# A change to a kernel

A Trainium2 kernel in raw Bass. Each change is traced through the code before it is run; then its result is given, and at the end why.

## The inputs

From the reference program:

~~~python
D_MODEL = 1024
BATCH = 1
SEQ = 1024
DEPTH = 1
DEC_BATCH = 1
DEC_SEQ = 64
PAST_LEN = 512
CHUNK = 64
D_CONV = 1024
CONV_W = 3
N_HEADS = 16
N_KV_HEADS = 4
HEAD_DIM = 64
GQA_GROUP = N_HEADS // N_KV_HEADS
WINDOW = 128
WINDOW_CHUNKS = WINDOW // CHUNK
ROPE_THETA = 10000.0
ATTN_SCALE = HEAD_DIM ** -0.5
N_EXPERTS = 64
TOP_K = 8
N_EXPERT_GROUPS = 8
TOPK_GROUPS = 4
D_EXPERT = 256
D_SHARED = 256
ROUTED_SCALE = 2.5
DISPATCH_BLOCK = 128
EPS = 1e-6
Q_DIM = N_HEADS * HEAD_DIM
KV_DIM = N_KV_HEADS * HEAD_DIM
SPLITS = (D_CONV, D_CONV, D_CONV, Q_DIM, KV_DIM, KV_DIM, D_MODEL, D_MODEL)
D_IN = sum(SPLITS)
kernel_name = 'hybrid_stream_conv_swa_moe_step'
_drawn_inputs = setup_inputs
def setup_inputs(seed: int = 0) -> dict:
    key = jax.random.key(seed)
    ks = jax.random.split(key, 24)
    def nrm(k, shape, s):
        return jax.random.normal(k, shape, jnp.float32) * s
    L = DEPTH
    return {
        'x_prompt': nrm(ks[0], (BATCH, SEQ, D_MODEL), 1.0),
        'x_sample': nrm(ks[1], (DEC_BATCH, DEC_SEQ, D_MODEL), 1.0),
        'cache_k': nrm(ks[2], (L, DEC_BATCH, WINDOW, N_KV_HEADS, HEAD_DIM), 1.0),
        'cache_v': nrm(ks[3], (L, DEC_BATCH, WINDOW, N_KV_HEADS, HEAD_DIM), 1.0),
        'state_conv': nrm(ks[4], (L, DEC_BATCH, CONV_W - 1, D_CONV), 1.0),
        'c_prompt': nrm(ks[5], (BATCH, D_MODEL), 1.0),
        'c_sample': nrm(ks[6], (DEC_BATCH, D_MODEL), 1.0),
        'w_ada': nrm(ks[7], (L, D_MODEL, 6 * D_MODEL), 0.5 * D_MODEL ** -0.5),
        'b_ada': nrm(ks[8], (L, 6 * D_MODEL), 0.02),
        'w_in': nrm(ks[9], (L, D_MODEL, D_IN), D_MODEL ** -0.5),
        'w_conv': nrm(ks[10], (L, CONV_W, D_CONV), CONV_W ** -0.5),
        'w_conv_out': nrm(ks[11], (L, D_CONV, D_MODEL), D_CONV ** -0.5),
        'w_attn_o': nrm(ks[12], (L, Q_DIM, D_MODEL), Q_DIM ** -0.5),
        'attn_sinks': nrm(ks[13], (L, N_HEADS), 0.5),
        'w_mix_out': nrm(ks[14], (L, D_MODEL, D_MODEL), D_MODEL ** -0.5),
        'w_router': nrm(ks[15], (L, D_MODEL, N_EXPERTS), D_MODEL ** -0.5),
        'router_bias': nrm(ks[16], (L, N_EXPERTS), 0.01),
        'w_exp_gate': nrm(ks[17], (L, N_EXPERTS, D_MODEL, D_EXPERT), D_MODEL ** -0.5),
        'w_exp_up': nrm(ks[18], (L, N_EXPERTS, D_MODEL, D_EXPERT), D_MODEL ** -0.5),
        'w_exp_down': nrm(ks[19], (L, N_EXPERTS, D_EXPERT, D_MODEL), D_EXPERT ** -0.5),
        'w_sh_gate': nrm(ks[20], (L, D_MODEL, D_SHARED), D_MODEL ** -0.5),
        'w_sh_up': nrm(ks[21], (L, D_MODEL, D_SHARED), D_MODEL ** -0.5),
        'w_sh_down': nrm(ks[22], (L, D_SHARED, D_MODEL), D_SHARED ** -0.5),
        'final_gain': 1.0 + nrm(ks[23], (D_MODEL,), 0.02),
    }
def setup_inputs(seed=0):
    import zlib
    import numpy as np
    out = dict(_drawn_inputs(seed))
    spreads = {}
    factors = {'attn_sinks': 8.0, 'final_gain': 2.904}
    for name, (base, spread) in spreads.items():
        noise = np.random.default_rng([zlib.crc32(name.encode()), seed]).standard_normal(out[name].shape)
        drawn = base * np.exp(spread * noise) if base else spread * noise
        out[name] = __import__('jax').numpy.asarray(drawn.astype(out[name].dtype))
    for name, factor in factors.items():
        out[name] = (out[name] * factor).astype(out[name].dtype)
    return out
~~~

## The kernel

This version passes the check below. Parts that the changes do not touch are left out, as marked.

~~~python
import numpy as np
import concourse.bass as bass
from concourse import mybir
from contextlib import ExitStack
F32 = mybir.dt.float32
F32R = mybir.dt.float32r
BF16 = mybir.dt.bfloat16
I32 = mybir.dt.int32
ALU = mybir.AluOpType
ACT = mybir.ActivationFunctionType
AX = mybir.AxisListType
P = 128
D = 1024
KT = D // P
# ... lines 15 to 19 left out
CHUNK = 64
WINDOW = 128
NQ, NKV, HD = 16, 4, 64
# ... lines 23 to 36 left out
NCOL = NBP
# ... lines 38 to 83 left out
class Program:
    def __init__(self, nc, I, O):
        self.nc, self.I, self.O = nc, I, O
# ... lines 87 to 89 left out
    def link_of(self, eng, name):
        if name not in self.links:
            self.links[name] = Link(eng, self.kept_sem(f"chain_{name}"))
# ... lines 93 to 98 left out
    def kept_sem(self, name):
        return self.top.enter_context(self.nc.semaphore(name))
# ... lines 101 to 107 left out
    def sb(self, name, shape, dt=F32):
        cm = self.nc.sbuf_tensor(name, shape, dt)
        t = cm.__enter__()
        self.live[name] = cm
        return t
# ... lines 113 to 120 left out
    def load_ahead(self, sp, src, cols, sem):
        sp.dma_start(self.w_ahead[:, :, :], src[:, cols].rearrange("(k p) n -> p k n", p=P)).then_inc(sem, 16)
    def free(self, *names):
        for n in names:
            self.live.pop(n).__exit__(None, None, None)
    def build(self):
        nc = self.nc
        self.live = {}
        with self.top:
# ... lines 130 to 132 left out
            self.mod_rows = nc.dram_tensor("mod_rows", (96, P), F32, kind="Internal").ap()
# ... lines 134 to 136 left out
            self.loaded_con = self.kept_sem("loaded_con")
            self.stored = self.kept_sem("stored")
            self.n_stored = 0
            self.place_w = self.sb("place_w", [P, NCOL])
            self.place_x = self.sb("place_x", [P, NCOL], I32)
            self.blk_ord = self.sb("blk_ord", [1, NBP], I32)
            self.blk_split = self.sb("blk_split", [1, NBP], I32)
            self.ord_e = self.sb("ord_e", [1, NE], I32)
            self.blk_e = self.sb("blk_e", [1, NBP], I32)
            self.n_pairs = self.sb("n_pairs", [1, 1], I32)
            SHARED = DSH // P * (TOK + D)
            self.cv_split = self.alias("cv_split", [P, 8, D], F32R)[:, 2:8, :]
# ... lines 149 to 154 stand in the diff
            self.wqkv = early_late[:, 0:2 * KT * 512].rearrange("p (b k n) -> p b k n", b=2, k=KT)
            self.oT = early_late[:, 0:KT * TOK].rearrange("p (k n) -> p k n", k=KT)
            self.mix_room = early_late[:, SHARED:NT * D]
            self.cv_room = early_late[:, :]
            self.h_lo, self.hT = self.both("hT", [P, KT, TOK])
            self.oT_hi, self.cT = self.both("third", [P, KT, TOK])
            self.qT = self.cT[:, :, :].rearrange("p k n -> p (k n)").rearrange("p (n h q) -> p n h q", n=17, q=CHUNK)
            self.cT_lo, self.h2T = self.oT_hi, self.cT
            self.h_hi, self.mix_w = self.both("fourth", [P, KT, TOK])
            self.w_ahead = self.sb("w_ahead", [P, KT, P])
# ... lines 165 to 168 left out
            self.end_stage()
            self.attention()
# ... lines 171 to 176 stand in the diff
            self.conv_branch()
            self.end_stage()
            self.branch("cv", C_GC, "w_conv_out", self.cT, self.cT_hi, self.cT_lo)
# ... lines 180 to 186 stand in the diff
            self.free("shared_again")
            self.combine()
            self.end_stage()
    def x_rows(self, t):
        return self.I["x_prompt"][0, t * P:(t + 1) * P, :] if t < NT - 1 else self.I["x_sample"][0]
    def front(self):
        nc, I = self.nc, self.I
        S = self.sem
        c_loaded, b_loaded, m_zeroed = S("c_loaded"), S("b_ada_loaded"), S("mrow_zeroed")
        w_ring = [S(f"w_ada_slot{i}") for i in range(4)]
        c_sig, c_silu, ada_step, row_done, mod_t, mod_col, mod_stored = map(
            S, ("c_sig", "c_silu", "ada_step", "ada_row", "mod_t", "mod_col", "mod_stored"))
# ... lines 199 to 204 stand in the diff
        w_ada = I["w_ada"][0].rearrange("(p k) n -> k p n", k=KT)
        hT, mod = self.hT, self.modcol
# ... lines 207 to 209 left out
        with ExitStack() as st:
# ... lines 211 to 222 left out
            tcos, tsin = (self.w_ahead[:, 4 * i:4 * i + 4, :].rearrange("p k n -> p (k n)") for i in range(2))
# ... lines 224 to 233 left out
            NSTEP = 3 * KT
            LATER = range(3, 11)
            with nc.Block() as block:
                @block.sync
                def _(sp):
                    self.clear_old(sp)
                    def step(s):
                        rnd, k = divmod(s, KT)
                        if s >= 4:
                            sp.wait_ge(ada_step, s - 3)
                        sp.dma_start(ring[:, s % 4, :], w_ada[k][:, rnd * 2048:(rnd + 1) * 2048]).then_inc(w_ring[s % 4], 16)
# ... lines 245 to 247 left out
                    for g, c in enumerate(("c_prompt", "c_sample")):
                        sp.dma_start(c_ld[:, g, :], I[c][0].rearrange("(p k) -> p k", k=KT)).then_inc(c_loaded, 16)
# ... lines 250 to 262 stand in the diff
                    O = self.O
                    keep = WINDOW - DEC
                    for o, c in (("sample_k", "cache_k"), ("sample_v", "cache_v")):
                        sp.dma_start(O[o][0, 0, 0:keep].rearrange("w h d -> w (h d)"),
                                     I[c][0, 0, DEC:WINDOW].rearrange("w h d -> w (h d)")).then_inc(self.stored, 16)
                    sp.wait_ge(row_done, 3)
                    rows = self.mod_rows.rearrange("(g r c j) p -> c g r (j p)", g=2, r=3, c=4)
                    for c in range(4):
                        sp.dma_start(rows[c], mrow[32 * c:32 * c + 2, :, :]).then_inc(mod_stored, 16)
                    sp.wait_ge(kst, 2)
                    sp.wait_ge(vst, 2)
                    for g, (ok, ov) in enumerate((("prompt_k", "prompt_v"), ("sample_k", "sample_v"))):
                        a, b = (0, P) if g == 0 else (keep, WINDOW)
                        sp.dma_start(O[ok][0, 0, a:b].rearrange("w h d -> w (h d)"), kkeep[0:b - a, g, :]).then_inc(self.stored, 16)
                        sp.dma_start(O[ov][0, 0, a:b].rearrange("w h d -> w (h d)"), vkeep[0:b - a, g, :]).then_inc(self.stored, 16)
                    self.n_stored += 6
                    sp.wait_ge(self.stored, 16 * self.n_stored)
                    sp.wait_ge(kc, 48)
                    sp.wait_ge(mod_stored, 64)
                @block.gpsimd
# ... lines 283 to 288 stand in the diff
                @block.tensor
                def _(pe):
                    def step(s):
                        rnd, k = divmod(s, KT)
                        pe.wait_ge(w_ring[s % 4], 16 * (s // 4 + 1))
                        if rnd and k == 0:
                            pe.wait_ge(row_done, rnd)
                        for c in range(4):
                            last = pe.matmul(pm[32 * c:32 * c + 32, :], cT[:, k, :], ring[:, s % 4, c * 512:(c + 1) * 512],
                                             start=(k == 0), stop=(k == KT - 1))
                        last.then_inc(ada_step, 1)
# ... lines 300 to 319 left out
                    for s in range(KT):
                        step(s)
# ... lines 322 to 357 left out
                def _(dve):
                    link = self.link_of(dve, "dve")
                    def norm(t):
                        R = rows_of(t)
                        dve.wait_ge(sq, t + 1)
                        dve.tensor_scalar(m[:R, t:t + 1], ss[:R, t:t + 1], 1.0 / D, EPS, ALU.mult, ALU.add).then_inc(ms, 1)
# ... lines 364 to 367 left out
                        dve.tensor_scalar(xn[:R, t % 2, :], x[:R, t % 3, :], ri[:R, t:t + 1], None,
                                          ALU.mult).then_inc(xn_ready, 1)
# ... lines 370 to 378 left out
                    def row(rnd):
                        dve.wait_ge(ada_step, (rnd + 1) * KT)
                        dve.scalar_tensor_tensor(mrow[:, rnd, :], pm[:, :], one[:, rnd:rnd + 1], mrow[:, rnd, :],
                                                 ALU.add, ALU.add).then_inc(row_done, 1)
                    def rope(u):
# ... lines 384 to 390 left out
                        src, tc, ts = halves(pp[u % 2]), halves(tcos), halves(tsin)
# ... lines 392 to 398 left out
                        for half, sign in enumerate((ALU.subtract, ALU.add)):
# ... lines 400 to 402 left out
                            else:
                                dst = rot[:R, u % 2, :].rearrange("p (h w s d) -> p h w s d", w=2, s=2, d=HALF)[:, :, :, half, :]
                                a, b = (v[:, :, half, :].unsqueeze(2).to_broadcast([R, nh, 2, HALF]) for v in (tc, ts))
# ... lines 406 to 418 left out
                    dve.tensor_tensor(cT[:, :, 0:2].rearrange("p k g -> p g k"), c_ld[:, :, :], c_sg[:, :, :],
                                      ALU.mult).then_inc(c_silu, 1)
# ... lines 421 to 433 left out
                    for u in range(NU):
# ... lines 435 to 437 left out
                        if u + 4 < NT:
                            norm(u + 4)
# ... lines 440 to 445 stand in the diff
                    bias = I["b_ada"][0].rearrange("(r c n) -> c r n", r=3, c=4)
                    for c in range(4):
                        act.dma_start(mrow[32 * c:32 * c + 2, :, :], bias[c].partition_broadcast(2)).then_inc(b_loaded, 16)
                    act.dma_start(self.con[:, :], I["con"]).then_inc(self.loaded_con, 16)
# ... lines 450 to 459 left out
                    def evac(t):
# ... lines 461 to 463 left out
                        for k in range(4):
                            last = act.activation(hT[:, k, t * P:t * P + R], npt[:, 0, k * P:k * P + R],
# ... lines 466 to 468 left out
                    def values(u):
# ... lines 470 to 475 left out
                        if t < NT - 1:
                            act.copy(V2[:, 2 * t, :], v)
                            if t:
                                act.copy(V2[CHUNK:P, 2 * t - 1, :], v[0:CHUNK])
                            last = act.copy(V2[0:CHUNK, 2 * t + 1, :], v[CHUNK:P])
                        else:
                            last = act.copy(V2[0:CHUNK, 18, :], v)
                        last.then_inc(v_ev, 1)
                    def heads(u):
# ... lines 485 to 487 left out
                        if cb < 2:
                            for c in range(R // CHUNK):
                                last = act.copy(qT[:, 2 * t + c, cb * 4:cb * 4 + 4, :], pt[u % 2][:, :, c * CHUNK:(c + 1) * CHUNK])
# ... lines 491 to 509 left out
                    heads(NU - 1)
                    act.wait_ge(q_t, NU + 1)
                    act.copy(kT[:, :, SEQ:SEQ + WINDOW], pt[NU % 2][:, :, :]).then_inc(q_ev, 1)
# ... lines 513 to 520 stand in the diff
        hT, hs = self.hT, (self.h_hi, self.h_lo)
        kT, qT, V2, oT = self.kT, self.qT, self.V2, self.oT
        units = [(n, hf) for n in range(17) for hf in range(2)]
        def keys(n):
            if n == 16:
                return SEQ, WINDOW, DEC, 16, 18
            if n == 0:
                return 0, CHUNK, 0, 0, None
            if n == 1:
                return 0, P, 0, 0, None
            return (n - 2) * CHUNK, P, CHUNK, n - 2, n
# ... lines 532 to 540 stand in the diff
            es = sb("at_es", [P, 2, 4])
            rs = sb("at_rs", [P, 2, 4])
            z = sb("at_z", [P, 2, 4])
# ... lines 544 to 546 left out
            pt2 = sb("at_pt2", [CHUNK, 2, 512])
            sc = [ps(f"at_s{i}", [P, 2, 512]) for i in range(2)]
            p1 = ps("at_p1", [P, 512])
            p2 = ps("at_p2", [CHUNK, 512])
            po = [ps(f"at_po{i}", [P, 512]) for i in range(2)]
            with nc.Block() as block:
# ... lines 553 to 561 stand in the diff
                        pool.tensor_copy(hs[0][:, k, :], hT[:, k, :]).then_inc(h_hi_done, 1)
                @block.tensor
                def _(pe):
                    def scores(u):
                        n, hf = units[u]
                        ks, a, b, _, _ = keys(n)
                        if u >= 2:
                            pe.wait_ge(sexp, u - 1)
                        for i in (0, 2, 1, 3):
                            half, g = slice(i // 2 * HD, i // 2 * HD + HD), hf * 2 + i % 2
                            last = pe.matmul(sc[u % 2][:, i // 2, (i % 2) * 192:(i % 2) * 192 + a + b],
                                             qT[half, n, 2 * g:2 * g + 2, :], kT[half, g, ks:ks + a + b],
                                             start=True, stop=True)
                        last.then_inc(sc_done, 1)
                    def transposes(u):
                        n, hf = units[u]
                        _, a, b, _, _ = keys(n)
                        pe.wait_ge(pn, u + 1)
                        if u:
                            pe.wait_ge(ev, u)
# ... lines 582 to 586 left out
                        last.then_inc(t1d, 1)
                    def values(u):
                        n, hf = units[u]
                        _, a, b, va, vb = keys(n)
                        pe.wait_ge(ev, u + 1)
                        if u >= 2:
                            pe.wait_ge(oev, u - 1)
                        for g in range(2):
                            kv = (hf * 2 + g) * HD
                            for at, keys_n, w in ((va, a, pt1), (vb, b, pt2)):
                                for half in range(2 if keys_n else 0):
                                    i = half * 2 + g
                                    last = pe.matmul(po[u % 2][half * HD:half * HD + HD, g * P:g * P + P], V2[0:keys_n, at, kv:kv + HD],
                                                     w[0:keys_n, u % 2, i * P:(i + 1) * P], start=(w is pt1), stop=(w is pt2 or b == 0))
                        last.then_inc(od, 1)
# ... lines 602 to 607 left out
                            values(u - 1)
                        transposes(u)
                    values(len(units) - 1)
# ... lines 611 to 623 stand in the diff
                        b2 = u % 2
                        dve.wait_ge(sc_done, u + 1)
                        v = sc[b2][:, :, 0:384].rearrange("p b (a k) -> p b a k", a=2)[:, :, :, 0:a + b]
                        link(dve.tensor_reduce(m[:, b2, :].rearrange("p (b a) -> p b a", b=2), v, AX.X, ALU.max))
                        link(dve.scalar_tensor_tensor(nm[:, b2, :], m[:, b2, :], -SCALE, nsink[:, hf * 4:hf * 4 + 4], ALU.mult, ALU.min))
                        dve.tensor_tensor(ds_[:, b2, :], sink[:, hf * 4:hf * 4 + 4], nm[:, b2, :], ALU.add).then_inc(mx, 1)
                    def tail(u):
# ... lines 631 to 633 left out
                        dve.wait_ge(sexp, u + 1)
                        link(dve.tensor_tensor(z[:, b2, :], rs[:, b2, :], es[:, b2, :], ALU.add))
                        link(dve.reciprocal(rz[:, b2, :], z[:, b2, :]))
                        dve.tensor_tensor(pr[:, b2, :, 0:a + b], pr[:, b2, :, 0:a + b],
                                          rz[:, b2, :].unsqueeze(2).to_broadcast([P, 4, a + b]), ALU.mult).then_inc(pn, 1)
                    def split_h(k):
                        dve.wait_ge(h_hi_done, k + 1)
                        dve.tensor_tensor(hs[1][:, k, :], hT[:, k, :], hs[0][:, k, :].bitcast(F32), ALU.subtract).then_inc(h_lo_done, 1)
# ... lines 642 to 650 left out
                def _(act):
                    link = self.link_of(act, "act")
                    def exps(u):
# ... lines 654 to 656 left out
                        act.wait_ge(mx, u + 1)
                        if u >= 2:
                            act.wait_ge(t1d, u - 1)
# ... lines 660 to 663 left out
                        last.then_inc(sexp, 1)
                    def evac(u):
                        n, hf = units[u]
                        _, a, b, _, _ = keys(n)
                        act.wait_ge(t1d, u + 1)
                        if u >= 2:
                            act.wait_ge(od, u - 1)
# ... lines 671 to 673 left out
                        last.then_inc(ev, 1)
                    def out(u):
                        n, hf = units[u]
                        act.wait_ge(od, u + 1)
                        act.copy(oT[:, hf * 4:hf * 4 + 4, n * CHUNK:(n + 1) * CHUNK],
                                 po[u % 2][:, 0:4 * CHUNK].rearrange("p (j q) -> p j q", q=CHUNK)).then_inc(oev, 1)
# ... lines 680 to 688 left out
    def conv_branch(self):
        nc, I, O = self.nc, self.I, self.O
        S = self.sem
# ... lines 692 to 699 stand in the diff
        h = (self.h_hi, self.h_lo)
        PASSES = ((0, 0), (0, 1), (1, 0))
        with ExitStack() as st:
            sb = lambda n, s, d=F32: st.enter_context(nc.sbuf_tensor(n, s, d))
            ps = lambda n, s, d=F32: st.enter_context(nc.psum_tensor(n, s, d))
# ... lines 705 to 712 stand in the diff
            acc = sb("cv_acc", [P, LEN - 2])
            tail = sb("cv_tail", [P, 32])
            ph = [ps(f"cv_ph{i}", [P, 4, 512]) for i in range(2)]
            COLS = (C_C, C_X, C_B)
            def pieces(half):
                p = ph[half]
# ... lines 719 to 721 left out
                return ap.rearrange("p (c n) -> p c n", n=CH) if n == 3 * CH else ap
            with nc.Block() as block:
# ... lines 724 to 731 stand in the diff
                        sp.dma_start(w[jj % 3][:, :, :], w_in[:, cols].rearrange("(k p) n -> p k n", p=P)).then_inc(w_loaded[jj % 3], 16)
                    for jj in range(1, 3):
                        load(0, jj)
                    def step(i, jjs):
                        for jj in jjs:
                            sp.wait_ge(w_lo, i * 6 + (jj + 1))
                            load(i, jj + 3)
                    with sp.Fori(0, KT // 2 - 1) as i:
                        step(i, range(6))
                    step(KT // 2 - 1, range(3))
                    sp.wait_ge(w_lo, 3 * KT - 2)
                    self.load_ahead(sp, w_in, slice(C_GC, C_GC + P), self.branch_w["cv"])
                    sp.wait_ge(tail_ev, 1)
# ... lines 745 to 751 stand in the diff
                    pe.transpose(ph[0][:, 0, 0:40], rows[:, :], self.ident[0:40, 0:40]).then_inc(st_t, 1)
                    pe.wait_ge(st_ev, 1)
                    with pe.Fori(0, KT // 2) as i:
                        for s in range(2):
                            before = ((x_read, 0, 2), (b_read, 0, 2), (c_read, 1, 0)) if s == 0 else \
                                     ((x_read, 1, 2), (b_read, 1, 2), (c_read, 2, 0))
                            for x in range(3):
# ... lines 759 to 768 left out
                                last.then_inc(job, 1)
                    pe.wait_ge(tail_ready, 1)
                    pe.transpose(ph[0][0:32, 0, 0:P], tail[:, :], self.ident).then_inc(tail_t, 1)
                @block.scalar
                def _(act):
# ... lines 774 to 776 left out
                    def step(i, last):
                        for jj in range(6):
                            s = jj // 3
                            act.wait_ge(job, i * 6 + (jj + 1))
                            if jj % 3 == 0:
                                act.wait_ge(x_read, i * 2 + (s + 1))
                                act.copy(cb[s][:, :].rearrange("p (c n) -> p c n", n=CH), ph[(3 * s) % 2][:, :, 0:CH]).then_inc(c_read, 1)
                            if jj < 3 or not last:
                                split(i, jj + 3)
# ... lines 786 to 788 left out
                    with act.Fori(0, KT // 2 - 1) as i:
                        step(i, False)
                    step(KT // 2 - 1, True)
                    act.wait_ge(tail_t, 1)
                    act.copy(trow[:, :], ph[0][0:32, 0, 0:P]).then_inc(tail_ev, 1)
                @block.vector
                def _(dve):
                    own = S("cv_dve_link")
                    dve.sem_inc(x_read, 2)
# ... lines 798 to 808 stand in the diff
                                          ALU.subtract).then_inc(w_lo, 1)
# ... lines 810 to 815 stand in the diff
                            count[0] += 1
                            ins.then_inc(own, 1)
                            dve.wait_ge(own, i * PER + count[0])
                        for s in range(2):
                            m = i * 2 + s
                            if s == 0 or not last_step:
                                split(i, 3 * s + 3)
                            link(dve.tensor_copy(u[s][:, SEQ + 2:SEQ + 4],
                                                 wst[:, 24:40].rearrange("p (j k) -> p j k", k=KT)[:, :, bass.ds(m, 1)].rearrange("p j k -> p (j k)")))
                            dve.wait_ge(job, i * 6 + (3 * s + 2))
                            dve.wait_ge(c_read, i * 2 + (s + 1))
                            for at, pv, a, b in pieces((3 * s + 1) % 2):
                                last = dve.tensor_tensor(cut(u[s][:, at + 2:at + 2 + b - a], b - a), cut(cb[s][:, a:b], b - a), pv, ALU.mult)
                            last.then_inc(x_read, 1)
                            dve.wait_ge(x_read, i * 2 + (s + 3))
                            if s == 0 or not last_step:
                                split(i, 3 * s + 4)
                            n = LEN - 2
                            link(dve.tensor_scalar(acc[:, :], u[s][:, 0:n], wst[:, bass.ds(m, 1)], None, ALU.mult))
                            link(dve.scalar_tensor_tensor(acc[:, :], u[s][:, 1:1 + n], wst[:, bass.ds(m + 8, 1)], acc[:, :], ALU.mult, ALU.add))
                            link(dve.scalar_tensor_tensor(acc[:, :], u[s][:, 2:2 + n], wst[:, bass.ds(m + 16, 1)], acc[:, :], ALU.mult, ALU.add))
                            for g, at in enumerate((SEQ, SEQ + DEC + 2)):
                                link(dve.tensor_copy(tail[:, g * 16:g * 16 + 16].rearrange("p (j k) -> p j k", k=KT)[:, :, bass.ds(m, 1)].rearrange("p j k -> p (j k)"),
                                                u[s][:, at:at + 2]))
                            dve.wait_ge(job, i * 6 + (3 * s + 3))
                            for at, pv, a, b in pieces((3 * s + 2) % 2):
                                dst = cT[:, :, a:b][:, bass.ds(m, 1), :].rearrange("p k n -> p (k n)")
                                last = dve.tensor_tensor(cut(dst, b - a), cut(acc[:, at:at + b - a], b - a), pv, ALU.mult)
                            last.then_inc(b_read, 1)
                            dve.wait_ge(b_read, i * 2 + (s + 3))
                            if s == 0 or not last_step:
                                split(i, 3 * s + 5)
                            link(dve.tensor_copy(acc[:, 0:2], u[s][:, 0:2]))
                        assert count[0] - 2 == PER, count
                    with dve.Fori(0, KT // 2 - 1) as i:
                        step(i, False)
                    step(KT // 2 - 1, True)
                    dve.engine_nop()
                    dve.sem_inc(tail_ready, 1)
    def branch(self, name, gate_at, out_name, x32, x_hi, x_lo):
        nc, I = self.nc, self.I
        S = self.sem
        first = name == "at"
        loaded = self.branch_w[name]
# ... lines 860 to 866 stand in the diff
            self.mix_x = v[:, 6 * D:8 * D].rearrange("p (t n) -> p t n", t=2)
            self.mix_bc_loaded, self.mix_w_loaded = self.kept_sem("mx_bc"), self.kept_sem("mx_w")
            self.mix_x_loaded = [self.kept_sem(f"mx_x{i}") for i in range(2)]
# ... lines 870 to 872 left out
        mT, w = self.mT, self.w_ahead
        with ExitStack() as st:
# ... lines 875 to 879 left out
            with nc.Block() as block:
                @block.sync
                def _(sp):
                    self.clear_old(sp)
                    def load(o, i):
# ... lines 885 to 890 stand in the diff
                        sp.wait_ge(w_lo, i * 2 + 2)
                        load(0, i + 1)
                    sp.wait_ge(w_lo, KT * 2 - 1)
                    load(1, KT - 1)
                    if first:
                        sp.wait_ge(w_lo, KT * 2)
                        self.load_ahead(sp, I["w_in"][0], slice(C_C, C_C + P), self.conv_w)
                    else:
                        sp.wait_ge(job, KT * 2 - 1)
                        sp.dma_start(self.mix_w[:, :, 0:D], I["w_mix_out"][0].rearrange("(k p) n -> p k n", p=P)).then_inc(self.mix_w_loaded, 16)
                        for g in range(2):
                            for n, v in enumerate((G1, SH2, SC2)):
                                at = (g * 48 + v * 8) * P
# ... lines 904 to 909 stand in the diff
                        for o, (v, read) in enumerate(((h, sig), (x, y))):
                            pe.wait_ge(read, i + 1)
# ... lines 912 to 920 left out
                            last.then_inc(job, 1)
                @block.scalar
                def _(act):
# ... lines 924 to 926 left out
                    def step(i, last):
                        act.wait_ge(job, i * 2 + 1)
                        act.wait_ge(y, i + 1)
                        act.activation(t[:, :, :], ph[0][:, :, 0:CH], ACT.Sigmoid).then_inc(sig, 1)
                        if not last:
                            split(0, i + 1)
                            act.wait_ge(job, i * 2 + 2)
                            split(1, i + 1)
# ... lines 935 to 939 left out
                    with act.Fori(0, KT - 1) as i:
                        step(i, False)
                    step(KT - 1, True)
                @block.vector
                def _(dve):
# ... lines 945 to 948 left out
                    def step(i, last):
                        if not last:
                            split(0, i + 1)
                        dve.wait_ge(job, i * 2 + 2)
                        dve.wait_ge(sig, i + 2)
                        dst = mT[:, bass.ds(i, 1), :].rearrange("p k (c n) -> p (k c) n", n=CH)
                        if first:
                            dve.tensor_tensor(dst, t[:, :, :], ph[1][:, :, 0:CH], ALU.mult).then_inc(y, 1)
                        else:
                            dve.tensor_tensor(t[:, :, :], t[:, :, :], ph[1][:, :, 0:CH], ALU.mult).then_inc(summed, 1)
                            dve.wait_ge(summed, i + 1)
                            dve.tensor_tensor(dst, dst, t[:, :, :], ALU.add).then_inc(y, 1)
                        if not last:
                            split(1, i + 1)
# ... lines 963 to 971 left out
    def mix_and_route(self):
        nc, I = self.nc, self.I
        S = self.sem
# ... lines 975 to 984 left out
        con, mT, h2T = self.con, self.mT, self.h2T
# ... lines 986 to 989 left out
        NF = DSH // P
        units = [(c, f) for c in range(NCH) for f in range(NF)]
        EACH = NT * TOPK // (len(units) - 2)
        with ExitStack() as st:
# ... lines 994 to 1058 left out
            ptb, small = pl[0][:, 0:NCOL], pl[1]
# ... lines 1060 to 1069 left out
            with nc.Block() as block:
                @block.sync
                def _(sp):
                    self.clear_old(sp)
                    sp.dma_start(wr[:, :, :], I["w_router"][0].rearrange("(k p) n -> p k n", p=P)).then_inc(wr_loaded, 16)
                    sp.dma_start(bias[:, :], I["router_bias"][0].partition_broadcast(P)).then_inc(bias_l, 16)
# ... lines 1076 to 1085 left out
                    for t in range(NT):
# ... lines 1087 to 1092 left out
                        if t == 2:
                            for dst, n in ((wg, "w_sh_gate"), (wu, "w_sh_up"), (wdn, "w_sh_down")):
                                sp.dma_start(dst[:, :, :], I[n][0].rearrange("(k p) n -> p k n", p=P)).then_inc(sh_loaded, 16)
# ... lines 1096 to 1225 left out
                def _(dve):
                    link = self.link_of(dve, "dve")
                    def norm(t):
# ... lines 1229 to 1239 left out
                        dve.tensor_scalar(m[:R, t:t + 1], ss[:R, t:t + 1], 1.0 / D, EPS, ALU.mult, ALU.add).then_inc(ms, 1)
# ... lines 1241 to 1247 left out
                    def choose(t):
# ... lines 1249 to 1269 left out
                        dve.tensor_scalar(v, v, rsum[:, t:t + 1], ROUTED_SCALE, ALU.mult, ALU.mult).then_inc(chosen, 1)
# ... lines 1271 to 1273 left out
                    def silu(q):
                        c, f = units[q]
                        dve.wait_ge(sh_sig, q + 1)
                        dve.tensor_tensor(s_[:, q % 2, :], s_[:, q % 2, :], ph(q)[:, 0, 0:CH], ALU.mult).then_inc(sh_gated, 1)
                        dve.wait_ge(sh_gated, q + 1)
                        dve.tensor_tensor(a_[:, f, c * CH:(c + 1) * CH], s_[:, q % 2, :], ph(q)[:, 1, 0:CH], ALU.mult).then_inc(sh_done, 1)
# ... lines 1280 to 1337 left out
                    def one_hot(n):
# ... lines 1339 to 1341 left out
                        dve.tensor_scalar(hc[:, n % RING, :], con[:, C_IC:C_IC + NCOL], hif[:, n:n + 1],
                                          con[:, C_VAL + n:C_VAL + n + 1], ALU.is_equal, ALU.mult).then_inc(hot, 1)
# ... lines 1344 to 1363 left out
    def experts(self):
        nc, I = self.nc, self.I
        S = self.sem
        NF = DE // P
        w_loaded = [S(f"ex_w{i}") for i in range(3)]
        rows_gathered, y_stored = ([self.kept_sem(f"ex_{n}{i}") for i in range(2)] for n in ("rows_gathered", "y_stored"))
# ... lines 1370 to 1384 left out
        with ExitStack() as st:
# ... lines 1386 to 1397 left out
            hT = [sb(f"ex_hT_{n}", [P, NF, P], F32R) for n in ("hi", "lo")]
# ... lines 1399 to 1425 left out
            with nc.Block() as block:
                @block.sync
                def _(sp):
# ... lines 1429 to 1431 left out
                    def load(p, e, slot):
                        src = srcs[p][bass.ds(e, 1)].rearrange("e (p k) n -> p (e k n)", p=P)
# ... lines 1434 to 1437 left out
                        sp.dma_start(dst, src).then_inc(w_loaded[p], 16)
# ... lines 1439 to 1441 left out
                    first, second = expert(0), expert(1)
# ... lines 1443 to 1523 left out
                def _(pe):
                    m = pairs_of(pe)
                    def rows(o, landed, lo_value):
# ... lines 1527 to 1581 left out
                    def step(b, next_rows=None):
                        ordinal = table(pe, self.blk_ord, b + 1, NE - 1)
                        gates(b + 1, ordinal, ordinal % 2)
                        if next_rows is not None:
                            rows(*next_rows)
                        downs(b, pe.snap(before, min_val=0, max_val=NE - 1))
                        pe.reg_mov(before, ordinal)
                        hiddens(b + 1)
# ... lines 1590 to 1595 left out
                def _(act):
# ... lines 1597 to 1618 left out
                    def hiddens(b):
                        act.wait_ge(h_transposed, b + 1)
                        act.copy(hT[0][:, :, :], ph[:, :, :]).then_inc(h_hi, 1)
# ... lines 1622 to 1645 left out
                    def step(o, b, landed, last=False):
                        sigmoid(b + 1)
                        if not last:
                            columns(b + 2)
                            later = table(act, self.blk_split, b + 2, NE - 1)
                            with act.If(later >= 1):
                                split_gu(later, later % 2)
                        y_out(o, b, landed)
                        hiddens(b + 1)
                        if not last:
                            following = table(act, self.blk_split, b + 1, NE - 1)
                            with act.If(following >= 1):
                                split_dn(following, following % 2)
# ... lines 1659 to 1664 left out
                def _(dve):
# ... lines 1666 to 1681 left out
                    def silu(b):
                        dve.wait_ge(sig_done, b + 1)
                        dve.wait_ge(weights, b + 1)
                        dve.scalar_tensor_tensor(s_[:, :], s_[:, :], place_w[:, bass.ds(b, 1)], pgu[:, 0:DE],
                                                 ALU.mult, ALU.mult).then_inc(silu_done, 1)
                        dve.wait_ge(silu_done, b + 1)
                        dve.tensor_tensor(s_[:, :], s_[:, :], pgu[:, DE:2 * DE], ALU.mult).then_inc(hidden, 1)
                    def hiddens(b):
                        dve.wait_ge(h_hi, b + 1)
                        dve.tensor_tensor(hT[1][:, :, :], ph[:, :, :], hT[0][:, :, :].bitcast(F32), ALU.subtract).then_inc(h_lo, 1)
# ... lines 1692 to 1704 left out
                    def step(b, last=False):
                        silu(b + 1)
                        if not last:
                            columns(b + 2)
                            later = table(dve, self.blk_split, b + 2, NE - 1)
                            with dve.If(later >= 1):
                                split_gu(later, later % 2)
                        hiddens(b + 1)
                        if not last:
                            following = table(dve, self.blk_split, b + 1, NE - 1)
                            with dve.If(following >= 1):
                                split_dn(following, following % 2)
# ... lines 1717 to 1720 left out
    def combine(self):
        nc, I, O = self.nc, self.I, self.O
        S = self.sem
# ... lines 1724 to 1729 left out
        with ExitStack() as st:
# ... lines 1731 to 1738 left out
            with nc.Block() as block:
                @block.sync
                def _(sp):
                    self.clear_old(sp)
                    def gate_rows(g):
                        at = (g * 48 + G2 * 8) * P
                        sp.dma_start(g2b[:, g, :], flat[at:at + D].partition_broadcast(P)).then_inc(g2_loaded[g], 16)
                    gate_rows(0)
                    for t in range(NT):
                        R = rows_of(t)
                        if t == 1:
                            sp.dma_start(gain[:, :], I["final_gain"].partition_broadcast(P)).then_inc(gl, 16)
# ... lines 1751 to 1763 left out
                def _(dve):
                    link = self.link_of(dve, "dve")
                    def out(t):
# ... lines 1767 to 1772 left out
                        dve.scalar_tensor_tensor(o[:R, t % 2, :], x2[:R, t, :], ri[:R, t:t + 1], gain[:R, :], ALU.mult, ALU.mult).then_inc(o_ready, 1)
                    for t in range(NT):
# ... lines 1775 to 1779 left out
                        dve.tensor_tensor(v, v, g2b[:R, g, :], ALU.mult).then_inc(gated, 1)
# ... lines 1781 to 1786 left out
                        dve.tensor_scalar(m[:R, t:t + 1], ss[:R, t:t + 1], 1.0 / D, EPS, ALU.mult, ALU.add).then_inc(ms, 1)
# ... lines 1788 to 1822 left out
~~~

## The check

Each version is built for the chip and then run in the instruction-level simulator with its race detector on. The run must end, and the outputs must be finite and agree with the reference within bounds. A version can fail by a data race, a semaphore race, a deadlock, NaN or inf, wrong values, a read of memory that it has not written, or a refusal by the build. The simulator fills memory that was never written with NaN and refuses most reads of bytes that still belong to an earlier tile.

## Change 1, to the kernel above

~~~diff
--- before.py
+++ after.py
@@ -149,6 +149,7 @@
             shared = self.alias("shared", [P, SHARED], F32)
             self.sh_a = shared[:, 0:DSH // P * TOK].rearrange("p (f n) -> p f n", n=TOK)
             self.sh_wd = shared[:, DSH // P * TOK:SHARED].rearrange("p (f n) -> p f n", n=D)
+            self.sinks = self.sb("sinks", [P, 16 + NQ])
             self.oT_lo = self.cT_hi = self.alias("early_late_r", [P, KT, TOK], F32R)
             early_late = self.sb("early_late", [P, NT * D])
             self.mix_room = early_late[:, SHARED:NT * D]
@@ -171,6 +172,7 @@
             self.end_stage()
             self.free("V2", "kT")
             self.hot = self.alias("hot", [P, 16, P + NCOL], F32R)
+            self.cv_small = self.sb("cv_small", [P, 2, P])
             self.mT = self.sb("mT", [P, KT, TOK])
             self.branch("at", C_GA, "w_attn_o", self.oT, self.oT_hi, self.oT_lo)
             self.end_stage()
@@ -180,7 +182,7 @@
             self.end_stage()
             self.mix_and_route()
             self.end_stage()
-            self.free("mT", "w_ahead", "fourth", "third", "hT", "early_late")
+            self.free("mT", "cv_small", "w_ahead", "fourth", "third", "hT", "early_late")
             self.sb("shared_again", [P, SHARED])
             self.experts()
             self.end_stage()
@@ -199,6 +201,7 @@
         x_loaded = [self.kept_sem(f"x_loaded{i}") for i in range(3)]
         sq, ms, rt, xn_ready, xt, ev_a, ev_v = map(S, ("n1_sq", "n1_ms", "n1_root", "n1_xn", "n1_xt", "n1_ev_act", "n1_ev_dve"))
         w_loaded = [S(f"wq_loaded{i}") for i in range(2)]
+        sink_loaded = S("sink_loaded")
         proj, rot_done, roped, q_t, q_ev, v_ev, kc, kst, vst = map(
             S, ("qkv_proj", "qkv_read", "qkv_roped", "qkv_t", "qkv_ev", "qkv_v_ev", "kcache", "k_tail", "v_tail"))
         w_in = I["w_in"][0]
@@ -250,13 +253,16 @@
                     for s in range(KT):
                         step(s)
                     projection(0)
+                    for s in range(KT, KT + 4):
+                        step(s)
                     projection(1)
-                    for s in range(KT, NSTEP - 2):
+                    for s in range(KT + 4, NSTEP - 2):
                         step(s)
                     sp.wait_ge(proj, NT)
                     projection(2)
                     for s in range(NSTEP - 2, NSTEP):
                         step(s)
+                    sp.dma_start(self.sinks[:, 16:16 + NQ], I["attn_sinks"][0].partition_broadcast(P)).then_inc(sink_loaded, 16)
                     for twin in range(2):
                         sp.dma_start(kc_ld[:, :, twin, :], I["cache_k"][0, 0]).then_inc(kc, 16)
                     sp.dma_start(V2[:, 16, :], I["cache_v"][0, 0].rearrange("w h d -> w (h d)")).then_inc(kc, 16)
@@ -283,6 +289,8 @@
                 def _(pool):
                     for t in range(NT):
                         R = rows_of(t)
+                        if t == 1:
+                            pool.wait_ge(ada_step, KT - 2)
                         if t >= 3:
                             pool.wait_ge(xn_ready, t - 2)
                         pool.dma_start(x[:R, t % 3, :], self.x_rows(t)).then_inc(x_loaded[t % 3], 16)
@@ -440,6 +448,13 @@
                         for rnd, end in ((1, LATER[3]), (2, LATER[7])):
                             if u == end:
                                 row(rnd)
+                    dve.wait_ge(sink_loaded, 16)
+                    for h in range(2):
+                        half = slice(h * CHUNK, (h + 1) * CHUNK)
+                        by_set = self.sinks[half, 16:16 + NQ].rearrange("q (f g h p) -> q f p g h", f=2, g=2, h=2)[:, :, :, :, h]
+                        last = dve.tensor_copy(self.sinks[half, 0:8].rearrange("q (f p g) -> q f p g", f=2, p=2), by_set)
+                    link(last)
+                    dve.tensor_scalar(self.sinks[:, 8:16], self.sinks[:, 0:8], -1.0, None, ALU.mult)
                 @block.scalar
                 def _(act):
                     act.wait_ge(m_zeroed, 1)
@@ -513,8 +528,8 @@
     def attention(self):
         nc, I = self.nc, self.I
         S = self.sem
-        sk, sc_done, mx, sexp, pn, t1d, ev, od, oev = map(
-            S, ("sink_loaded", "at_scores", "at_max", "at_exp", "at_probs", "at_t", "at_ev",
+        sc_done, mx, sexp, pn, t1d, ev, od, oev = map(
+            S, ("at_scores", "at_max", "at_exp", "at_probs", "at_t", "at_ev",
                 "at_o", "at_oev"))
         h_hi_done, h_lo_done = S("h_hi"), S("h_lo")
         self.branch_w = {"at": self.kept_sem("mg_at_w"), "cv": self.kept_sem("mg_cv_w")}
@@ -532,9 +547,7 @@
         with ExitStack() as st:
             sb = lambda n, s, d=F32: st.enter_context(nc.sbuf_tensor(n, s, d))
             ps = lambda n, s, d=F32: st.enter_context(nc.psum_tensor(n, s, d))
-            sink_ld = sb("sink_ld", [P, NQ])
-            sink = sb("sink", [P, 8])
-            nsink = sb("nsink", [P, 8])
+            sink, nsink = self.sinks[:, 0:8], self.sinks[:, 8:16]
             m = sb("at_m", [P, 2, 4])
             nm = sb("at_nm", [P, 2, 4])
             ds_ = sb("at_ds", [P, 2, 4])
@@ -553,9 +566,7 @@
                 @block.sync
                 def _(sp):
                     self.clear_old(sp)
-                    sp.dma_start(sink_ld[:, :], I["attn_sinks"][0].partition_broadcast(P)).then_inc(sk, 16)
                     self.load_ahead(sp, I["w_in"][0], slice(C_GA, C_GA + P), self.branch_w["at"])
-                    sp.wait_ge(sk, 16)
                 @block.gpsimd
                 def _(pool):
                     for k in range(KT):
@@ -611,13 +622,6 @@
                 @block.vector
                 def _(dve):
                     link = self.link_of(dve, "dve")
-                    dve.wait_ge(sk, 16)
-                    for h in range(2):
-                        half = slice(h * CHUNK, (h + 1) * CHUNK)
-                        by_set = sink_ld[half, :].rearrange("q (f g h p) -> q f p g h", f=2, g=2, h=2)[:, :, :, :, h]
-                        last = dve.tensor_copy(sink[half, :].rearrange("q (f p g) -> q f p g", f=2, p=2), by_set)
-                    link(last)
-                    link(dve.tensor_scalar(nsink[:, :], sink[:, :], -1.0, None, ALU.mult))
                     def head(u):
                         n, hf = units[u]
                         _, a, b, _, _ = keys(n)
@@ -692,8 +696,9 @@
         LEN = SEQ + DEC + 4
         w_in = I["w_in"][0]
         w_loaded = [self.conv_w, S("cv_w1"), S("cv_w2")]
-        small, job, c_read, x_read, b_read, st_t, st_ev, tail_ready, tail_t, tail_ev = map(
-            S, ("cv_small", "cv_job", "cv_c_read", "cv_x_read", "cv_b_read", "cv_state_t", "cv_state_ev",
+        small = self.conv_small
+        job, c_read, x_read, b_read, st_t, st_ev, tail_ready, tail_t, tail_ev = map(
+            S, ("cv_job", "cv_c_read", "cv_x_read", "cv_b_read", "cv_state_t", "cv_state_ev",
                 "cv_tail_ready", "cv_tail_t", "cv_tail_ev"))
         w_hi, w_lo = S("cv_w_hi"), S("cv_w_lo")
         cT = self.cT
@@ -705,8 +710,7 @@
             piece = lambda i: self.cv_room[:, i * D:(i + 1) * D].rearrange("p (k n) -> p k n", k=KT)
             w = [self.w_ahead, piece(0), piece(1)]
             wp = [[self.cv_split[:, 2 * i + j, :].rearrange("p (k n) -> p k n", k=KT) for j in range(2)] for i in range(3)]
-            rows = piece(8)[0:40, 0, :]
-            trow = piece(8)[0:32, 1, :]
+            rows, trow = self.cv_small[0:40, 0, :], self.cv_small[0:32, 1, :]
             wst = sb("cv_wst", [P, 40])
             cb = [sb(f"cv_c{i}", [P, TOK]) for i in range(2)]
             u = [sb(f"cv_u{i}", [P, LEN]) for i in range(2)]
@@ -724,8 +728,6 @@
                 @block.sync
                 def _(sp):
                     self.clear_old(sp)
-                    sp.dma_start(rows[0:24, :], I["w_conv"][0].rearrange("i (k p) -> (i k) p", p=P)).then_inc(small, 16)
-                    sp.dma_start(rows[24:40, :], I["state_conv"][0, 0].rearrange("i (k p) -> (i k) p", p=P)).then_inc(small, 16)
                     def load(i, jj):
                         at = COLS[jj % 3] + jj // 3 * P
                         cols = slice(at, at + P) if isinstance(i, int) and i == 0 else bass.ds(i * 256 + at, P)
@@ -745,7 +747,6 @@
                     for g, o in enumerate(("prompt_conv", "sample_conv")):
                         sp.dma_start(O[o][0, 0].rearrange("i (k p) -> (i k) p", p=P), trow[g * 16:(g + 1) * 16, :]).then_inc(self.stored, 16)
                     self.n_stored += 2
-                    sp.wait_ge(self.stored, 16 * self.n_stored)
                 @block.tensor
                 def _(pe):
                     pe.wait_ge(small, 32)
@@ -798,11 +799,7 @@
                     dve.sem_inc(b_read, 2)
                     dve.wait_ge(st_t, 1)
                     dve.tensor_copy(wst[:, :], ph[0][:, 0, 0:40]).then_inc(st_ev, 1)
-                    dve.wait_ge(st_ev, 1)
-                    for s in range(2):
-                        dve.memset(u[s][:, :], 0.0).then_inc(own, 1)
                     PER = 14
-                    dve.wait_ge(own, 2)
                     def split(i, jj):
                         dve.wait_ge(w_hi, i * 6 + (jj + 1))
                         dve.tensor_tensor(wp[jj % 3][1][:, :, :], w[jj % 3][:, :, :], wp[jj % 3][0][:, :, :].bitcast(F32),
@@ -810,6 +807,10 @@
                     split(0, 0)
                     split(0, 1)
                     split(0, 2)
+                    for s in range(2):
+                        dve.memset(u[s][:, :], 0.0).then_inc(own, 1)
+                    dve.wait_ge(own, 2)
+                    dve.wait_ge(st_ev, 1)
                     def step(i, last_step):
                         count = [2]
                         def link(ins):
@@ -860,7 +861,7 @@
         job, sig, y, w_hi, w_lo, x_hi_done, x_lo_done = map(
             S, (f"mg_{name}_{n}" for n in ("job", "sig", "y", "w_hi", "w_lo", "x_hi", "x_lo")))
         if first:
-            self.conv_w = self.kept_sem("cv_w0")
+            self.conv_w, self.conv_small = self.kept_sem("cv_w0"), self.kept_sem("cv_small")
         else:
             v = self.hT[:, :, :].rearrange("p k n -> p (k n)")
             self.mix_bc = v[:, 0:6 * D].rearrange("p (g v n) -> p g v n", g=2, v=3)
@@ -885,6 +886,9 @@
                         src, at = ((I["w_in"][0], gate_at), (I[out_name][0], 0))[o]
                         cols = bass.ds(i * P + at, P) if not isinstance(i, int) else slice(i * P + at, i * P + at + P)
                         sp.dma_start(w[:, :, :], src[:, cols].rearrange("(k p) n -> p k n", p=P)).then_inc(loaded, 16)
+                    if first:
+                        for a, b, src in ((0, 24, I["w_conv"][0]), (24, 40, I["state_conv"][0, 0])):
+                            sp.dma_start(self.cv_small[a:b, 0, :], src.rearrange("i (k p) -> (i k) p", p=P)).then_inc(self.conv_small, 16)
                     with sp.Fori(0, KT - 1) as i:
                         sp.wait_ge(w_lo, i * 2 + 1)
                         load(1, i)
@@ -904,6 +908,7 @@
                                 sp.dma_start(self.mix_bc[:, g, n, :], flat[at:at + D].partition_broadcast(P)).then_inc(self.mix_bc_loaded, 16)
                         for tile in range(2):
                             sp.dma_start(self.mix_x[:, tile, :], self.x_rows(tile)).then_inc(self.mix_x_loaded[tile], 16)
+                        sp.wait_ge(self.stored, 16 * self.n_stored)
                 @block.tensor
                 def _(pe):
                     with pe.Fori(0, KT) as i:
~~~

### Trace

1. The hunks, in order.
 - `build`: new `self.sinks` [P, 32] F32 (128 B), placed between the aliases `cv_split`/`shared` and the alias/buffer pair `early_late_r`/`early_late`.
 - `build`: new `self.cv_small` [P, 2, P] (1024 B), placed between the alias `hot` and `mT`; the `free` list gains it.
 - `front`: semaphore `sink_loaded`; four w_ada steps move ahead of `projection(1)`; a sinks DMA into columns 16:32; pool waits for `ada_step >= 6` at t == 1; DVE builds `sinks[:, 0:16]`.
 - `attention`: the load, the wait, the three buffers and the DVE preparation are removed; `sink`/`nsink` become slices.
 - `conv_branch`: `small` becomes a kept semaphore; `rows`/`trow` move from `piece(8)` to `cv_small`; the two loads and the final `stored` wait are removed; the memsets and the `st_ev` wait follow the first three splits.
 - `branch`: creates `conv_small`, issues the loads when `first`, and waits for `stored` in the other call.

2. Placement of `sinks`. `alias(name, shape, dt)` takes no target buffer, and its body is left out. Its calls always stand just before a real allocation: `early_late_r` before `early_late`, `hot` before `mT`. No argument could name another address, so an alias takes the address at which the next `sb` will be put. In the old code `cv_split`, `shared` and `early_late_r` therefore all start where `early_late` starts. Does the new line keep that? `self.sb("sinks", ...)` now takes that address, and `early_late` follows 32 words later. `early_late_r` is requested after `sinks`, so it still matches. `cv_split` and `shared` are requested before it, so they start 32 words below `early_late`.

3. Consequence for `shared`. It covers `early_late` words -32 to SHARED-33. `mix_room` starts at word SHARED, so it stays clear. The first 32 words lie on `sinks`, whose last printed reader is in attention, while the shared expert is computed in `mix_and_route`. In the experts stage `shared_again` reserves SHARED words above `sinks`, and `sinks` itself is never freed, so all of `shared` remains reserved. This use closes.

4. Consequence for `cv_split`. It is an [P, 8, D] view cut to 2:8, meant to cover words 2048 to 8191 of `early_late`. The old `rows` in `piece(8)` started at word 8192, exactly after it, which confirms the intended common base. With the shift it covers words 2016 to 8159.
 The weight slots are `w = [self.w_ahead, piece(0), piece(1)]`, with `piece(i)` taken from `cv_room = early_late[:, :]`. So `w[2]` is words 1024 to 2047. `wp[0][0]` is `cv_split[:, 0, :]`, now words 2016 to 3039. Words 2016 to 2047 belong to both: k = 7, n = 96..127 of `w[2]`, and k = 0, n = 0..31 of `wp[0][0]`.

5. Are those accesses ordered? SP issues `load(0, 1)` and `load(0, 2)` at once; the second is a DMA into `w[2]` that increments `w_loaded[2]`. The writer of `wp[0][0]` is the Scalar engine's half of the split for jj = 0. Its body is left out, but the DVE partner reads `wp[jj % 3][0]` after `w_hi >= i*6 + jj + 1`, and slot 0's weights come from `w_ahead` with `self.conv_w`. Splitting slot 0 has no data reason to wait for `w_loaded[2]`. DVE's `split(0, 0)` reads `wp[0][0]` after `w_hi >= 1`, with `w[2]`'s DMA possibly in flight. PE reads it for job 1, while the DMA has no wait on PE.
 Middle trip: `step` waits for `w_lo >= i*6 + jj + 1` and then loads jj + 3. For jj = 2 it overwrites `w[2]` once split 2 is done. PE's job for slot 0 of the next group reads `wp[0][0]` around that time, and the splits for jj = 3 write it. The load into `w[2]` is ordered only by `w_lo`, not by that PE read nor by the jj = 3 high split. Even if the first DMA happened to land first, the values would be damaged: the high part would replace 32 columns of `w[2]` before split 2. An ordered schedule would give wrong weights, and the actual one is unordered.

6. Does anything fail before conv? The new pool wait needs `ada_step` 6. That takes PE steps 0 to 5; SP's step 5 waits for `ada_step >= 2`, so the ring advances without x tile 1. PE's lines before those steps are left out, but the printed `c_silu` producer works on `c_ld`, not x. The moved steps 8 to 11 wait for `ada_step` 5 to 8, which PE reaches in `for s in range(KT)` before any unit needs `projection(1)`. Step 12 waits for 9 and comes after `projection(1)`. No cycle is visible.

7. The sinks preparation. DVE waits for `sink_loaded >= 16`, copies both halves, `link`s the last copy, then writes columns 8:16. The final `tensor_scalar` has no increment. Its first reader is in the next Block, after the stage end. Other last writes, such as attention's final `oT` copy, are likewise consumed across that boundary. `end_stage` is left out, so its exact ordering is not printed. The first half's copy precedes the linked one on the in-order engine. The Trainium skill's Vector page warns of a stale same-engine read only with no intervening instruction or semaphore, and here the link waits.

8. `cv_small`. The loads write rows 0:24 and 24:40, 16 each, and PE waits for `small >= 32` on a kept semaphore, so `clear_old` does not target it. `trow` uses block 1, separate from `rows`. The store DMAs read it past the conv block, and the cv branch waits for 16*8 = 128 on `stored`. `hot` now starts at `cv_small` and ends 256 words earlier in `mT`; its use in routing comes after that wait. The free order `mT`, `cv_small`, `w_ahead` reverses allocation. This closes.

9. The reordered DVE start in conv. Splits need only `w_hi`; the memsets precede `own >= 2`, and `st_ev` is waited for before `step` reads `wst`. PE waits for `st_ev` before `ph[0]` is reused. No hang results.

10. Weighing. The decisive fault is the 32-word shift of `cv_split` against `cv_room`: `w[2]`'s DMA and the accesses to `wp[0][0]` share 128 bytes per partition with no ordering. The race detector should meet this in the conv stage before any output is compared. Wrong values are the second possibility. The residual doubt is the unseen body of `alias`. The forecast is a data race.

Verdict before the run: it fails with a data race (chance of passing: 14 in 100).

### Result

The version failed with a data race.

~~~text
RaceCondition: Single-core race (core 0)
WRITE(early_late) without proper synchronization with prior op WRITE(cv_split) which is Activation instruction #431, but this WRITE is only synchronized with Activation instructions through #430. The current op is SDMA packets on HWDGE queue of SP (qSPDynamicHW) engines 0,1,2,3,4,5,6,7,8,9,10,11,12,13,14,15 (#63 on engine 0).
Prior Instruction I-4336 : ACT TensorCopy wait:S[cv_w0]>=16 out=[dt.float32r@cv_split_set+2048:[[8192, 128], [1, 1024]]] in=[dt.float32@w_ahead_set:[[1024, 128], [1, 1024]]]  update:S[cv_w_hi]++1
Current Instruction I-3638 :  SP DMACopy out=[dt.float32@early_late_set+1024:[[9216, 128], [128, 8], [1, 128]]] in=[dt.float32@in_w_in_set:[[6656, 128], [851968, 8], [1, 128]]] queue=qSPDynamicHW mode=Copy oob_is_err=True cce_op=AluOpType.bypass single_packet=False ant_dge_precooked=True  update:S[cv_w2]+=16
~~~

## Trying a fix

Step 4 found this: ACT #431 writes `cv_split` from element 2048, which is `wp[0][0]`; the SP DMA updating `cv_w2` writes `early_late` from 1024, which is `w[2]`. The repair tried here restores the aliases' common base, by putting `sinks` below `cv_split` and `shared` alike.

~~~diff
--- before.py
+++ after.py
@@ -145,4 +145,5 @@
             self.blk_e = self.sb("blk_e", [1, NBP], I32)
             self.n_pairs = self.sb("n_pairs", [1, 1], I32)
+            self.sinks = self.sb("sinks", [P, 16 + NQ])
             SHARED = DSH // P * (TOK + D)
             self.cv_split = self.alias("cv_split", [P, 8, D], F32R)[:, 2:8, :]
@@ -150,5 +151,4 @@
             self.sh_a = shared[:, 0:DSH // P * TOK].rearrange("p (f n) -> p f n", n=TOK)
             self.sh_wd = shared[:, DSH // P * TOK:SHARED].rearrange("p (f n) -> p f n", n=D)
-            self.sinks = self.sb("sinks", [P, 16 + NQ])
             self.oT_lo = self.cT_hi = self.alias("early_late_r", [P, KT, TOK], F32R)
             early_late = self.sb("early_late", [P, NT * D])
~~~

With `sinks` allocated first, `cv_split`, `shared` and `early_late_r` should again start where `early_late` starts, so `cv_split` begins at word 2048, just past `w[2]`. The space total is unchanged. The run stopped in the conv stage, so the moved `stored` wait, the later `trow` reads and the shifted `hot` alias are still untested; their printed ordering looks sound. A pass is likely. Chance of passing: 88 in 100.

The patched version passed the check.

The run confirms that the restored base removes the overlap and that the later stages hold as they stand; the patched version was not run on a chip. The patch cures the fault: it adds no order, gives up no overlap and keeps every part of the change. Moving the allocation puts `shared` right as well, so no other place needs mending. No hunk is proven alone. That an alias takes the next allocation's address rests on a left-out body.

## Why change 1 failed

The rule comes from the order of allocation: an alias takes the address of the next `sb`, so a buffer inserted between an alias and its buffer moves them apart. The body of `alias` is not printed, but the runs bear this out. Before the change nothing ordered the `w[2]` load against the split into `wp[0][0]`; only disjoint addresses protected them. A chip would be harmed: the overlapping bytes are real, and either write can damage the other's weights.

The trace in hindsight. The forecast was right. Steps 2, 4 and 5 decided it: the shift of 32 words, the overlap, and the unordered load and split. The recounts hold: 1024 + 7*128 + 96 = 2016; `stored` reaches 16*(6 + 2) = 128; steps 8 to 11 wait for 5 to 8. Step 2 inferred the unprinted `alias` rule, and step 5 the unprinted Scalar split; the message supports both. The wrong weights in step 5 come from the same overlap and are gone in the patched version. Its sentence "An ordered schedule would give wrong weights" is too wide: it holds for the order named just before it, but an order that ends the uses of `wp[0][0]` before the load into `w[2]`, and split 2 before the next write of `wp[0][0]`, would keep the weights right. The doubts of steps 6 and 7, on the unprinted PE lines and `end_stage`, are closed for the simulator by the pass, since those lines stay.

To carry over. When a buffer is inserted into code that places aliases by allocation order, list every alias requested before it whose buffer is allocated after it, and every view of that buffer. Recompute both word ranges from the shifted base, and check the order and the lifetime of the uses wherever they now overlap.
